# A change to a kernel

A Trainium2 kernel in raw Bass. Each change is traced through the code before it is run; then its result is given, and at the end why.

## The inputs

From the reference program:

~~~python
D_MODEL = 1024
BATCH = 1
SEQ = 1024
DEPTH = 1
CHUNK = 64
D_MLSTM = D_MODEL // 2
D_POOL = D_MODEL - D_MLSTM
N_HEADS = 4
HEAD_DIM = D_MLSTM // N_HEADS
CONV_WIDTH = 4
POOL_WINDOWS = (2, 4, 8, 16)
N_POOL_GROUPS = len(POOL_WINDOWS)
POOL_GROUP_DIM = D_POOL // N_POOL_GROUPS
N_EXPERT_GROUPS = 4
EXPERTS_PER_GROUP = 8
N_EXPERTS = N_EXPERT_GROUPS * EXPERTS_PER_GROUP
TOP_K = 2
D_EXPERT = D_MODEL // 2
MOE_BLOCK = 128
EPS = 1e-6
COL_U = 0
COL_V = COL_U + D_MLSTM
COL_O = COL_V + D_MLSTM
COL_I = COL_O + D_MLSTM
COL_F = COL_I + N_HEADS
COL_P = COL_F + N_HEADS
IN_COLS = COL_P + D_POOL
N_MIXERS = 3
N_HEADS_2 = 16
HEAD_DIM_2 = D_MODEL // N_HEADS_2
Q_BLOCK = 128
SG_CHUNK = 128
SG_WIDTH = D_MODEL
SG_GROUPS = 8
SG_GROUP_DIM = SG_WIDTH // SG_GROUPS
CONV_WIDTH_2 = 31
D_FF = 4 * D_MODEL
N_A = (DEPTH + 2) // N_MIXERS
N_B = (DEPTH + 1) // N_MIXERS
N_C = DEPTH // N_MIXERS
_drawn_inputs = setup_inputs
def setup_inputs(seed=0):
    out = dict(first_inputs(seed))
    for name, value in second_inputs(seed + 1).items():
        if name != "x":
            out[name + "_2"] = value
    return out
def setup_inputs(seed=0):
    import zlib
    import numpy as np
    out = dict(_drawn_inputs(seed))
    spreads = {}
    factors = {'b_igate': 200.0,
     'mlstm_norm_g': 3.845,
     'b_pool': 3.77,
     'b_router_group': 4.393,
     'b_router_expert': 4.141,
     'final_g': 2.733,
     'norm_mix_2': 7.982,
     'fox_q_norm_2': 8.0,
     'fox_k_norm_2': 8.0,
     'norm_mlp_2': 8.0}
    for name, (base, spread) in spreads.items():
        noise = np.random.default_rng([zlib.crc32(name.encode()), seed]).standard_normal(out[name].shape)
        drawn = base * np.exp(spread * noise) if base else spread * noise
        out[name] = jnp.asarray(drawn.astype(out[name].dtype))
    for name, factor in factors.items():
        out[name] = (out[name] * factor).astype(out[name].dtype)
    return out
~~~

## The kernel

This version passes the check below. Parts that the changes do not touch are left out, as marked.

~~~python
from contextlib import ExitStack
import concourse.bass as bass
from concourse import mybir
F32 = mybir.dt.float32
F32R = mybir.dt.float32r
I32 = mybir.dt.int32
U32 = mybir.dt.uint32
BF16 = mybir.dt.bfloat16
ALU = mybir.AluOpType
ACT = mybir.ActivationFunctionType
X = mybir.AxisListType.X
P = 128
S = 1024
D = 1024
TT = S // P
KT = D // P
HALF = 512
# ... lines 18 to 30 left out
HF = 16
DH = 64
PAIRS = HF // 2
FF = 4096
FB = FF // HALF
def build(nc, a, out):
    top = ExitStack()
    with top:
        def sbuf(ctx, name, shape, dt=F32):
            return ctx.enter_context(nc.sbuf_tensor(name, shape, dt))
        sems = []
        def phase(f, *more, free=True):
            def sem(name):
                sems.append(nc.alloc_semaphore(name))
                return sems[-1]
            f(nc, a, sbuf, sem, psum, bank, ident, ones, mhalf, mods, *more)
# ... lines 47 to 50 left out
        psum = top.enter_context(nc.psum_tensor("psum", [P, 8, HALF], F32))
        bank = [psum[:, i, :] for i in range(8)]
        ident = sbuf(top, "ident", [P, P])
        ones = sbuf(top, "ones", [P, P])
# ... lines 55 to 72 left out
def mixer(nc, a, sbuf, sem, psum, bank, ident, ones, mhalf, mods, x1_dram, moe_dram):
# ... lines 74 to 76 left out
    with ExitStack() as ctx:
# ... lines 78 to 86 left out
        with ExitStack() as c2:
# ... lines 88 to 135 left out
            with nc.Block() as block:
# ... lines 137 to 197 left out
                def _(pool):
                    pool.memset(bt[:], 0.0).then_inc(z, 1)
                    pool.memset(wg[:], 0.0).then_inc(z, 1)
                    pool.memset(ones[:], 1.0).then_inc(idm, 1)
                    pool.memset(ident[:], 0.0).then_inc(idm, 1)
                    pool.memset(mhalf[:], -0.5).then_inc(idm, 1)
                    pool.wait_ge(idm, 3)
                    pool.affine_select(out=ident[:], in_=ident[:], compare_op=ALU.not_equal, fill=1.0, base=0,
# ... lines 206 to 214 left out
                def _(act):
# ... lines 216 to 226 left out
                    def h_high(t):
                        act.wait_ge(s_tr, t + 1)
                        act.activation(hTh[:, :, t * P:(t + 1) * P], turned(t), ACT.Copy).then_inc(s_hh, 1)
                    def high(n):
# ... lines 231 to 236 left out
                        act.activation(wbh[:, n % 2], src, ACT.Copy).then_inc(s_hi, 1)
# ... lines 238 to 240 left out
                    def evac(n, hf):
# ... lines 242 to 247 left out
                        if kind in "uv":
                            ins = act.activation(uT[:, m, at], src, ACT.Copy)
                        elif kind == "p":
                            ins = act.activation(pp[:, m, at], src, ACT.Copy)
# ... lines 252 to 257 left out
                    def mod_row(b):
# ... lines 259 to 262 left out
                        act.activation(mrow, psum[0:1, 6:8, :].rearrange("p b n -> p (b n)"), ACT.Copy).then_inc(s_me, 1)
# ... lines 264 to 271 left out
                    act.activation(shift, psum[:, 0:2, :].rearrange("p b n -> p (b n)"), ACT.Copy).then_inc(s_shift, 1)
# ... lines 273 to 376 left out
                def _(pe):
                    def turn(t):
# ... lines 379 to 383 left out
                        for k in range(KT):
                            ins = pe.transpose(turned(t)[:, k, :], hrow[:, t % 2, k:D:KT], ident[:])
# ... lines 386 to 392 left out
                    def turn_values(m):
                        pe.wait_ge(ev, place[first["v"] + m, 1])
                        for b in range(2):
                            if m >= 1:
                                pe.wait_ge(s_vc, 2 * (m - 1) + b + 1)
                            for t in range(4):
                                at = (4 * b + t) * P
                                ins = pe.transpose(bank[4 + b][:, t * P:(t + 1) * P], uT[:, m, at:at + P], ident[:])
# ... lines 401 to 403 left out
                    pe.transpose(bank[7][:, 0:36], prow[:], ident[0:36, 0:36]).then_inc(pc, 1)
                    pe.wait_ge(s_f0, KT)
                    for q in range(2):
                        for hf in range(2):
                            ins = pe.matmul(bank[2 * q + hf], ones[:], acc[:, q, hf * HALF:(hf + 1) * HALF], start=True, stop=True)
# ... lines 409 to 425 left out
                    for n in range(2, NT):
# ... lines 427 to 430 left out
                        for b in range(len(later)):
                            if summed_in[b] == n:
# ... lines 433 to 435 left out
                                for hf in range(2):
                                    ins = pe.matmul(bank[6 + hf][0:1, :], ones[:, 0:1], acc[:, b % 2, hf * HALF:(hf + 1) * HALF], start=True, stop=True)
# ... lines 438 to 442 left out
        with ExitStack() as c2:
# ... lines 444 to 469 left out
            with ExitStack() as c3:
                ps2 = sbuf(c3, "pool_sums", [P, 2, POOL_PAD + S])
                fix = sbuf(c3, "pool_fix", [P, HM, 16])
                with nc.Block() as block:
# ... lines 474 to 479 left out
                    def _(pe):
# ... lines 481 to 496 left out
                        for t in range(TT):
                            if t in (4,):
                                pe.wait_ge(g2, 1)
                            ins = pe.transpose(bank[4][:, (t % 4) * P:(t % 4 + 1) * P], packed[:, t * P:(t + 1) * P], ident[:])
# ... lines 501 to 536 left out
                    def _(act):
                        n = 0
                        for h in range(HM):
                            for dst, sc in ((qT, P ** -0.5), (kT, 1.0)):
                                for hf in range(2):
                                    act.wait_ge(q1, n + 1)
                                    act.activation(dst[:, h, hf * HALF:(hf + 1) * HALF], bank[(n + 2) % 4][:], ACT.Copy, scale=sc).then_inc(q2, 1)
# ... lines 544 to 555 left out
                        for t in range(TT):
                            act.wait_ge(q1, n + 1)
                            act.activation(ktok[:, t], bank[(n + 2) % 4][:].rearrange("p (h e) -> p h e", h=HM), ACT.Copy).then_inc(q2, 1)
                            n += 1
                        for half in range(2):
                            act.wait_ge(rdy, half + 1)
                            act.activation(pk[:, 4 * half:4 * half + 4, :], bank[4][:].rearrange("p (t r) -> p t r", r=P), ACT.Copy).then_inc(g2, 1)
                        act.wait_ge(rdy, 3)
                        act.activation(aprb[:], bank[5][:, 0:HM * NC_].rearrange("p (h c) -> p h c", c=NC_), ACT.Copy).then_inc(g2, 1)
                        for n in range(8):
                            act.wait_ge(rdy, 4 + n)
                            act.activation(NM[:, n // 2, (n % 2) * HALF:(n % 2 + 1) * HALF], bank[6 + n % 2][:], ACT.Copy).then_inc(g2, 1)
# ... lines 568 to 615 left out
            with ExitStack() as c3:
# ... lines 617 to 634 left out
                with nc.Block() as block:
# ... lines 636 to 642 left out
                    def _(pe):
# ... lines 644 to 648 left out
                        def turn(i):
# ... lines 650 to 652 left out
                            pe.transpose(bank[6 + i % 2][:, 0:P], hn[:, i % 2, :], ident[:]).then_inc(s_tr, 1)
# ... lines 654 to 672 left out
                    def _(act):
                        def decay(i):
# ... lines 675 to 681 left out
                            act.activation(vw[:, i % 2, :], vaug[:, c, h, :], ACT.Copy, scale=pk[:, c, 96 + h:97 + h]).then_inc(s_vw, 1)
# ... lines 683 to 768 left out
        with ExitStack() as c2:
# ... lines 770 to 784 left out
            with nc.Block() as block:
# ... lines 786 to 813 left out
                def _(act):
                    for n, (hf, k) in enumerate(steps):
                        if hf == 0:
                            act.activation(yh[:, k, :], yT[:, k, :], ACT.Copy).then_inc(s_yh, 1)
# ... lines 818 to 822 left out
                        act.activation(woh[:, n % 3, :], wo[:, n % 3, :], ACT.Copy).then_inc(s_wh, 1)
# ... lines 824 to 860 left out
def moe(nc, a, sbuf, sem, psum, bank, ident, ones, mhalf, mods, x1_dram, normed_dram, slots_dram, moe_dram, x2_out):
    NG = EG + NE
    with ExitStack() as ctx:
# ... lines 864 to 879 left out
        with ExitStack() as c2:
# ... lines 881 to 888 left out
            s_w, s_sq, s_e, s_rs, s_xn, s_tr, s_ht, s_lg, s_lc, s_rows, s_gain, s_sc = [sem("g_" + n) for n in
# ... lines 890 to 892 left out
            with nc.Block() as block:
# ... lines 894 to 925 left out
                def _(dve):
                    def copy_logits(t):
                        dve.wait_ge(s_lg, t + 1)
# ... lines 929 to 941 left out
                    for t in range(TT):
                        if t + 1 < TT:
                            normed(t + 1)
                        if t >= 2:
                            dve.wait_ge(s_lg, t - 1)
# ... lines 947 to 954 left out
                def _(pe):
                    pe.wait_ge(s_w, 64)
                    def route(t):
# ... lines 958 to 962 left out
                        pe.matmul(bank[4 + t % 2][:, 0:NG], ones[0:1, :], br[:], start=False, stop=True).then_inc(s_lg, 1)
                    for t in range(TT):
# ... lines 965 to 967 left out
                        for g in range(2):
                            for k in range(4 * g, 4 * g + 4):
                                ins = pe.transpose(bank[g + 2 * (t % 2)][:, (k % 4) * P:(k % 4 + 1) * P], xn[:, t % 2, k:D:KT], ident[:])
# ... lines 971 to 974 left out
        with ExitStack() as c2:
# ... lines 976 to 1014 left out
            s_c, s_ex, s_m, s_rk, s_ch, s_sl, s_z, s_sc, s_ld = [sem("t_" + n) for n in
                ("consts", "exps", "member", "ranks", "chain", "slots", "zeroed", "scattered", "loaded")]
            s_go, s_be = sem("t_go"), sem("t_block_experts")
            with nc.Block() as block:
# ... lines 1019 to 1049 left out
                def _(act):
                    act.wait_ge(s_go, 1)
                    act.activation(gex[:], gex[:], ACT.Exp).then_inc(s_ex, 1)
                    act.wait_ge(s_go, 2)
                    act.activation(ed[:], ed[:], ACT.Exp).then_inc(s_ex, 1)
# ... lines 1055 to 1066 left out
                def _(dve):
# ... lines 1068 to 1103 left out
                    dve.wait_ge(s_ex, 2)
# ... lines 1105 to 1141 left out
        with ExitStack() as c2:
# ... lines 1143 to 1154 left out
            s_ix, s_tr, s_hh, s_hl = [sem("b_" + n) for n in ("index", "turned", "h_high", "h_low")]
            s_wh, s_wl, s_us = [sem("b_" + n) for n in ("w_high", "w_low", "w_used")]
            s_sg, s_gg, s_gt, s_gh, s_gl, s_ob = [sem("b_" + n) for n in ("silu", "gated", "gatedT", "g_high", "g_low", "out_copied")]
# ... lines 1158 to 1175 left out
            def split_high(act, kind, n, s, par, halves=(0, 1)):
                act.wait_ge(ld[kind], n * 16 + 16)
                for c in halves:
# ... lines 1179 to 1181 left out
                    act.activation(wh[:, par, half], raw[kind][:, half], ACT.Copy).then_inc(s_wh, 1)
# ... lines 1183 to 1187 left out
            with nc.Block() as block:
# ... lines 1189 to 1240 left out
                def _(pe):
                    pe.sem_inc(s_ob, 1)
                    def turn(u):
                        for k in range(KT):
                            ins = pe.transpose(bank[k // 4][:, (k % 4) * P:(k % 4 + 1) * P], xg[:, u, k:D:KT], ident[:])
# ... lines 1246 to 1254 left out
                    def turn_gated():
                        for j in range(JT):
                            ins = pe.transpose(bank[4][:, j * P:(j + 1) * P], gg[:, j:DE:JT], ident[:])
# ... lines 1258 to 1292 left out
                def _(act):
                    act.sem_inc(s_out[0], 16)
                    act.sem_inc(s_out[1], 16)
                    def high_h(m):
# ... lines 1297 to 1299 left out
                        act.activation(hTh[:].rearrange("p k t -> p (k t)"), turned, ACT.Copy).then_inc(s_hh, 1)
# ... lines 1301 to 1307 left out
                    def step(n, u, left):
# ... lines 1309 to 1311 left out
                        act.activation(gTh[:], bank[4].rearrange("p (j t) -> p j t", t=P), ACT.Copy).then_inc(s_gh, 1)
# ... lines 1313 to 1323 left out
                        act.activation(ob[:, u, 0:HALF], bank[5], ACT.Copy)
                        act.activation(ob[:, u, HALF:D], bank[6], ACT.Copy).then_inc(s_ob, 1)
# ... lines 1326 to 1360 left out
        with ExitStack() as c2:
# ... lines 1362 to 1368 left out
            s_fg, s_a, s_b, s_m, s_y, s_sq, s_e, s_rs, s_o = [sem("e_" + n) for n in ("gain", "first", "second", "gated", "residual", "square", "eps", "rstd", "out")]
            s_g = [[sem(f"e_gather{k}{u}") for u in range(4)] for k in range(2)]
            s_st = [sem("e_store0"), sem("e_store1")]
            with nc.Block() as block:
                @block.sync
                def _(sp):
                    sp.dma_start(fg[:], a["final_g"].rearrange("(o n) -> o n", o=1).to_broadcast([P, D])).then_inc(s_fg, 16)
                    sp.dma_start(grow[:], mods[GATE_F:GATE_F + 1, :].to_broadcast([P, D])).then_inc(s_fg, 16)
                    for t in range(TT):
                        sp.wait_ge(s_o, t + 1)
# ... lines 1379 to 1400 left out
                def _(act):
# ... lines 1402 to 1406 left out
                    for t in range(TT):
# ... lines 1408 to 1410 left out
                        act.activation(yy[:, t % 2, :], r0[:, t % 4, :], ACT.Copy, scale=gate2[:, t, 0:1]).then_inc(s_a, 1)
# ... lines 1412 to 1415 left out
                def _(dve):
                    def close(t):
# ... lines 1418 to 1420 left out
                        dve.scalar_tensor_tensor(xo[:, t % 2, :], x1[:, t, :], stat[:, t, 1:2], fg[:], ALU.mult, ALU.mult).then_inc(s_o, 1)
# ... lines 1422 to 1440 left out
def norm_turn(nc, ctx, tag, sbuf, sem, psum, ident, mhalf, gain_row, mods, scale_at, shift_at, hTh, hTl, src, src_dram, ahead=None):
# ... lines 1442 to 1453 left out
    with nc.Block() as block:
# ... lines 1455 to 1468 left out
        def _(act):
            def high(t):
                act.wait_ge(s_tr, t + 1)
                act.activation(hTh[:, :, t * P:(t + 1) * P], turned(t), ACT.Copy).then_inc(s_hi, 1)
# ... lines 1473 to 1510 left out
        def _(pe):
            for t in range(TT):
# ... lines 1513 to 1515 left out
                for k in range(KT):
                    ins = pe.transpose(turned(t)[:, k, :], xn[:, t % 2, k:D:KT], ident[:])
                ins.then_inc(s_tr, 1)
def attention(nc, a, sbuf, sem, psum, bank, ident, ones, mhalf, mods, x2_dram, f_dram, o_dram):
    w_pk = a["fox_w_in_2"][0].rearrange("(p k) n -> p k n", k=KT)
    with ExitStack() as outer:
        hTh = sbuf(outer, "fox_hT_high", [P, KT, S], F32R)
        hTl = sbuf(outer, "fox_hT_low", [P, KT, S], F32R)
        with ExitStack() as c2:
            xl = sbuf(c2, "fox_x_rows", [P, 2, D])
            norm_turn(nc, c2, "f", sbuf, sem, psum, ident, mhalf, a["norm_mix_2"], mods, 6 + SCALE_A, 6 + SHIFT_A, hTh, hTl, xl, x2_dram)
        with ExitStack() as c2:
# ... lines 1528 to 1533 left out
            with nc.Block() as block:
                @block.sync
                def _(sp):
                    sp.wait_ge(s_z, 1)
                    sp.dma_start(wf[:, :, 0:HF], w_pk[:, :, 3 * D:3 * D + HF]).then_inc(s_wf, 16)
                    sp.dma_start(fb[:], a["fox_b_f_2"][0].rearrange("(h o) -> h o", o=1)).then_inc(s_wf, 16)
                    sp.wait_ge(s_ch, 7)
                    sp.dma_start(f_dram, fr[:, 1, :]).then_inc(s_st, 16)
                    sp.wait_ge(s_st, 16)
                @block.gpsimd
                def _(pool):
                    pool.memset(wf[:], 0.0).then_inc(s_z, 1)
                @block.tensor
                def _(pe):
                    pe.wait_ge(s_wl, 1)
                    for hf in range(2):
                        at = slice(hf * HALF, (hf + 1) * HALF)
                        for k in range(KT):
                            ins = split_mm(pe, bank[4 + hf], (wfh[:, k, :], wfl[:, k, :]), (hTh[:, k, at], hTl[:, k, at]), k == 0, k == KT - 1)
                        ins.then_inc(s_f, 1)
                @block.scalar
                def _(act):
                    act.wait_ge(s_wf, 32)
                    act.activation(wfh[:], wf[:], ACT.Copy).then_inc(s_wh, 1)
                    act.wait_ge(s_ch, 3)
                    act.activation(fr[:, 1, :], fr[:, 1, :], ACT.Exp, scale=-1.0).then_inc(s_ch, 1)
                    act.wait_ge(s_ch, 4)
                    act.activation(fr[:, 1, :], fr[:, 1, :], ACT.Ln, bias=1.0).then_inc(s_ch, 1)
                @block.vector
                def _(dve):
                    dve.wait_ge(s_wh, 1)
                    dve.tensor_tensor(wfl[:], wf[:], wfh[:].bitcast(F32), ALU.subtract).then_inc(s_wl, 1)
                    for hf in range(2):
                        dve.wait_ge(s_f, hf + 1)
                        dve.tensor_scalar(fr[:, 0, hf * HALF:(hf + 1) * HALF], bank[4 + hf][0:HF, :], fb[:], None, ALU.add).then_inc(s_ch, 1)
                    dve.wait_ge(s_ch, 2)
                    dve.scalar_tensor_tensor(fr[:, 1, :], fr[:, 0, :], -1.0, fr[:, 0, :], ALU.mult, ALU.max).then_inc(s_ch, 1)
                    dve.wait_ge(s_ch, 5)
                    dve.scalar_tensor_tensor(fr[:, 2, :], fr[:, 0, :], 0.0, fr[:, 1, :], ALU.min, ALU.subtract).then_inc(s_ch, 1)
                    dve.wait_ge(s_ch, 6)
                    dve.tensor_tensor_scan(fr[:, 1, :], fr[:, 2, :], fr[:, 2, :], 0.0, ALU.add, ALU.bypass).then_inc(s_ch, 1)
        with ExitStack() as c2:
            W3 = 3 * P
            QUADS = TT // 2
            NG = PAIRS * 2 * QUADS
            NT = PAIRS * TT
            NB = NT // 2
            w = sbuf(c2, "w_qkv", [P, KT // 2, W3])
            wh = sbuf(c2, "w_qkv_high", [P, KT, W3], F32R)
            wl = sbuf(c2, "w_qkv_low", [P, KT, W3], F32R)
            qs = sbuf(c2, "q_stacked", [P, 2, 2, S], F32R)
            kh = sbuf(c2, "k_high_twice", [P, 2, 2, S], F32R)
            kl = sbuf(c2, "k_low", [P, 2, 2, S], F32R)
            va = sbuf(c2, "v_high_low", [P, 2, TT, 4 * DH], F32R)
            qk = sbuf(c2, "qk_rows", [P, 4, 2 * P])
            sq = sbuf(c2, "qk_square", [P, 2, 2 * P])
            ss = sbuf(c2, "qk_sums", [P, 2, 8])
            F = sbuf(c2, "forget_sums", [P, 2, S])
            pb = [sbuf(c2, f"probs{g}", [P, (4 * g + 3) * P]) for g in range(4)]
# ... lines 1593 to 1598 stand in the diff
            gq = sbuf(c2, "qk_gain", [P, 3])
            mone = sbuf(c2, "minus_one", [P, 1])
            mn = sbuf(c2, "row_min", [P, 8])
            rs = sbuf(c2, "row_sum", [P, 8])
            rows = (slice(0, DH), slice(DH, P))
            s_gain, s_gn, s_c = sem("a_gain"), sem("a_gain_scaled"), sem("a_consts")
# ... lines 1605 to 1611 stand in the diff
            s_f = [sem("a_F0"), sem("a_F1")]
# ... lines 1613 to 1618 stand in the diff
            steps = range(-STEPS, NY)
            def where(n):
                i, r = divmod(n, 2 * QUADS)
                return i, r // QUADS, r % QUADS
            def group_at(y):
                n, b = blocks[y + AHEAD] if 0 <= y + AHEAD < NY else (None, 1)
                return n if b == 0 else None
            def left_at(y):
                n, b = blocks[y - 1] if y >= 1 else (None, None)
# ... lines 1628 to 1636 stand in the diff
            def batch_at(y):
                q = tile_at(y) if y >= -STEPS else None
                return q // 2 if q is not None and q % 2 == 1 else None
            z_block, z_batch = {}, {}
            for y in steps:
                if 0 <= y + 1 < NY:
                    z_block[blocks[y + 1]] = len(z_block) + len(z_batch)
                if batch_at(y - 2) is not None:
                    z_batch[batch_at(y - 2)] = len(z_block) + len(z_batch)
            holds = {z: ("block", y_block[nb]) for nb, z in z_block.items()} | {z: ("batch", m) for m, z in z_batch.items()}
            def probs(n, u):
                g = n % QUADS
                start = 0 if u == 0 else (2 * g + 1) * P
                return pb[g][:, start:start + (2 * g + 1 + u) * P]
            with nc.Block() as block:
                @block.sync
                def _(sp):
                    def weights(m):
                        i, c = divmod(m, 2)
                        if m >= 1:
                            sp.wait_ge(s_wl, m)
                        for g in range(3):
                            sp.dma_start(w[:, :, g * P:(g + 1) * P], w_pk[:, 4 * c:4 * c + 4, g * D + i * P:g * D + (i + 1) * P]).then_inc(s_w, 16)
                    def forget(i, h):
                        if i >= 1:
                            sp.wait_ge(s_add, 16 * (i - 1) + 8 * h + 8)
                        sp.dma_start(F[:, h, :], f_dram[2 * i + h:2 * i + h + 1, :].to_broadcast([P, S])).then_inc(s_f[h], 16)
                    weights(0)
                    for r in range(2):
                        for n, name in enumerate(("fox_q_norm_2", "fox_k_norm_2")):
                            sp.dma_start(gq[rows[r], n:n + 1], a[name][0].rearrange("(d o) -> d o", o=1)).then_inc(s_gain, 16)
                    weights(1)
                    forget(0, 0)
                    forget(0, 1)
                    for m in range(2, 5):
                        weights(m)
                    for i in range(PAIRS):
                        if i + 1 < PAIRS:
                            forget(i + 1, 0)
                            forget(i + 1, 1)
                        for m in (2 * i + 5, 2 * i + 6):
                            if m < 2 * PAIRS:
                                weights(m)
                        sp.wait_ge(s_o, 8 * i + 8)
                        sp.dma_start(o_dram[i * P:(i + 1) * P, :], o[:]).then_inc(s_st, 16)
                    sp.wait_ge(s_st, 16 * PAIRS)
                @block.gpsimd
                def _(pool):
                    pool.memset(cf[:], 0.0).then_inc(s_c, 1)
                    pool.memset(mone[:], -1.0).then_inc(s_c, 1)
                    pool.memset(kl[:].bitcast(F32), 0.0).then_inc(s_c, 1)
                    pool.tensor_copy(idb[:], ident[:]).then_inc(s_c, 1)
                    pool.wait_ge(s_c, 4)
                    pool.affine_select(out=cf[:], in_=cf[:], compare_op=ALU.is_ge, fill=-NEG, base=0,
                                       pattern=[[-1, P]], channel_multiplier=1).then_inc(s_c, 1)
                    pool.wait_ge(s_c, 5)
                    pool.tensor_copy(cm[:], cf[:]).then_inc(s_c, 1)
                    def root(m):
                        pool.wait_ge(s_ss, m + 1)
                        pool.tensor_scalar(ss[:, m % 2, :], ss[:, m % 2, :], 1.0 / DH, EPS, ALU.mult, ALU.add).then_inc(s_e, 1)
                        pool.wait_ge(s_e, m + 1)
                        pool.tensor_tensor(ss[:, m % 2, :], ss[:, m % 2, :], mhalf[:].to_broadcast([P, 8]), ALU.pow).then_inc(s_rq, 1)
                    def share(j):
                        n, u = divmod(j, 2)
# ... lines 1701 to 1707 stand in the diff
                        if group_at(y - 1) is not None:
                            for u in range(2):
                                share(2 * group_at(y - 1) + u)
                @block.tensor
                def _(pe):
                    pe.wait_ge(s_c, 6)
                    def project(q, k):
                        i, t = divmod(q, TT)
                        at = slice(t * P, (t + 1) * P)
                        if k == 0 and q >= 1:
                            pe.wait_ge(s_raw, q)
                            pe.wait_ge(s_vl, q)
                        if k % 4 == 0:
                            pe.wait_ge(s_wl, 2 * i + k // 4 + 1)
                        ins = split_mm(pe, bank[4][:, 0:W3], (hTh[:, k, at], hTl[:, k, at]), (wh[:, k, :], wl[:, k, :]), k == 0, k == KT - 1)
                        if k % 4 == 3:
                            ins.then_inc(s_pj, 1)
                    def logits(n, u):
                        i, h, g = where(n)
                        t, j = 2 * g + u, 2 * n + u
                        b = 2 * (j % 2)
                        if u == 0:
                            pe.wait_ge(s_bh, 4 * i + g + 1)
                            pe.wait_ge(s_bl, 4 * i + g + 1)
                        if j >= 2:
                            pe.wait_ge(s_add, j - 1)
                        width = (t + 1) * P
                        at = slice(t * P, width)
                        for c in range(0, width, HALF):
                            m = min(HALF, width - c)
                            pe.matmul(bank[b + c // HALF][:, 0:m], qs[:, i % 2, h, at], kh[:, i % 2, h, c:c + m], start=True, stop=False)
                            pe.matmul(bank[b + c // HALF][:, 0:m], qs[:, i % 2, h, at], kl[:, i % 2, h, c:c + m], start=False, stop=c + m < width)
                        pe.matmul(bank[b + c // HALF][:, m - P:m], idb[:], cm[:], start=False, stop=True).then_inc(s_lg, 1)
                    def bank_left(z):
                        if z >= 2:
                            kind, at = holds[z - 2]
                            pe.wait_ge(s_hi if kind == "block" else s_bh, at + 1)
                            pe.wait_ge(s_lo if kind == "block" else s_bl, at + 1)
                    def turn_probs(n, b):
                        i, h, g = where(n)
# ... lines 1748 to 1754 stand in the diff
                                    continue
                                at = (s % 2) * 2 * P + (u * P if s <= 2 * g else 0)
                                ins = pe.transpose(bank[5 + z % 2][:, at:at + P], probs(n, u)[:, s * P:(s + 1) * P], ident[:])
                        ins.then_inc(s_t, 1)
                    def weigh(n, b):
                        i, h, g = where(n)
                        y = y_block[n, b]
                        if b == 0 and n >= 1:
                            pe.wait_ge(s_o, n)
                        pe.wait_ge(s_lo, y + 1)
                        for s in (2 * b, 2 * b + 1):
                            v = va[:, i % 2, s, 2 * DH * h:2 * DH * (h + 1)]
                            if s <= 2 * g:
                                out_, at = bank[7][:, 0:2 * P], slice((s % 2) * 2 * P, (s % 2 + 1) * 2 * P)
                            else:
                                out_, at = bank[7][:, P:2 * P], slice(2 * P, 3 * P)
# ... lines 1771 to 1776 stand in the diff
                        pe.wait_ge(s_qn, m + 1)
                        for x in range(2):
                            for u in range(2):
                                ins = pe.transpose(bank[5 + z % 2][:, (2 * x + u) * P:(2 * x + u + 1) * P], qk[:, 2 * (m % 2) + u, x * P:(x + 1) * P], ident[:])
                        ins.then_inc(s_t, 1)
                    for y in steps:
                        if 0 <= y + 1 < NY:
                            turn_probs(*blocks[y + 1])
                        if group_at(y) is not None:
                            logits(group_at(y), 0)
                            logits(group_at(y), 1)
                        for q, k in products_at(y):
                            project(q, k)
                        if y >= 0:
                            weigh(*blocks[y])
                        if batch_at(y - 2) is not None:
                            turn_batch(batch_at(y - 2))
                @block.scalar
                def _(act):
                    def high_weights(m):
                        i, c = divmod(m, 2)
                        act.wait_ge(s_w, 48 * (m + 1))
                        if i >= 1:
                            act.wait_ge(s_pj, 2 * (TT * i - 1) + c + 1)
                        act.activation(wh[:, 4 * c:4 * c + 4, :], w[:], ACT.Copy).then_inc(s_wh, 1)
                    def exp(j):
                        n, u = divmod(j, 2)
                        act.wait_ge(s_add, j + 1)
                        act.activation(probs(n, u), probs(n, u), ACT.Exp, scale=-1.0, bias=mn[:, j % 8:j % 8 + 1],
                                       accum_out=rs[:, j % 8:j % 8 + 1]).then_inc(s_ex, 1)
                    def high_probs(n, b):
                        z, y = z_block[n, b], y_block[n, b]
                        width = HALF if b < n % QUADS else 3 * P
                        act.wait_ge(s_t, z + 1)
                        if y >= 2:
                            act.wait_ge(s_pv, y - 1)
# ... lines 1813 to 1830 stand in the diff
                            act.wait_ge(s_ss, m)
                        act.activation(sq[:], qk[:, 2 * (m % 2):2 * (m % 2) + 2, :], ACT.Square).then_inc(s_sq, 1)
                    def high_batch(m):
                        i, c = divmod(m, 4)
                        z = z_batch[m]
                        at = slice(2 * c * P, 2 * (c + 1) * P)
                        src = bank[5 + z % 2]
                        act.wait_ge(s_t, z + 1)
                        for h in range(2):
                            act.activation(qs[rows[h], i % 2, h, at], src[rows[h], 0:2 * P], ACT.Copy, scale=gq[rows[h], 2:3])
                            act.activation(kh[rows[h], i % 2, h, at], src[rows[h], 2 * P:HALF], ACT.Copy, scale=gq[rows[h], 1:2])
                            ins = act.activation(kh[rows[1 - h], i % 2, h, at], src[rows[h], 2 * P:HALF], ACT.Copy, scale=gq[rows[h], 1:2])
                        ins.then_inc(s_bh, 1)
                    high_weights(0)
                    high_weights(1)
                    act.wait_ge(s_gn, 1)
                    for y in steps:
                        if 0 <= y + 1 < NY:
                            high_probs(*blocks[y + 1])
                        if left_at(y) is not None:
                            copy_out(left_at(y))
                        if group_at(y - 1) is not None:
                            exp(2 * group_at(y - 1))
                            exp(2 * group_at(y - 1) + 1)
                        if batch_at(y - 3) is not None:
                            high_batch(batch_at(y - 3))
                        if y % STEPS == BUSY and y // STEPS + 2 < PAIRS:
                            high_weights(2 * (y // STEPS + 2))
                            high_weights(2 * (y // STEPS + 2) + 1)
                        if tile_at(y) is not None:
                            rows_out(tile_at(y))
                        if batch_at(y) is not None:
                            square(batch_at(y))
                    copy_out(NG - 1)
                @block.vector
                def _(dve):
                    def low_weights(m):
                        c = m % 2
                        dve.wait_ge(s_wh, m + 1)
                        dve.tensor_tensor(wl[:, 4 * c:4 * c + 4, :], w[:], wh[:, 4 * c:4 * c + 4, :].bitcast(F32), ALU.subtract).then_inc(s_wl, 1)
                    def forgotten(j):
                        n, u = divmod(j, 2)
                        i, h, g = where(n)
                        width = (2 * g + u + 1) * P
                        if u == 0 and g == 0:
                            dve.wait_ge(s_f[h], 16 * (i + 1))
                        if n >= QUADS and u == 0:
                            dve.wait_ge(s_t, z_block[n - QUADS, g] + 1)
                        dve.wait_ge(s_lg, j + 1)
                        b = 2 * (j % 2)
                        dve.tensor_tensor_reduce(probs(n, u), psum[:, b:b + 2, :].rearrange("p b n -> p (b n)")[:, 0:width], F[:, h, 0:width],
                                                 1.0, -NEG, ALU.add, ALU.min, mn[:, j % 8:j % 8 + 1]).then_inc(s_add, 1)
                    def low_probs(n, b):
                        z, y = z_block[n, b], y_block[n, b]
                        width = HALF if b < n % QUADS else 3 * P
                        dve.wait_ge(s_hi, y + 1)
                        dve.tensor_tensor(pTl[:, y % 2, 0:width], bank[5 + z % 2][:, 0:width], pTh[:, y % 2, 0:width].bitcast(F32), ALU.subtract).then_inc(s_lo, 1)
                    def add_out(n):
# ... lines 1889 to 1895 stand in the diff
                        v = va[:, i % 2, t, :].rearrange("p (a d) -> p a d", d=DH)
                        dve.tensor_tensor(v[:, 1:3, :], bank[4][:, 2 * P:W3].rearrange("p (h d) -> p h d", d=DH), v[:, 0:4:3, :].bitcast(F32), ALU.subtract).then_inc(s_vl, 1)
                    def sums(m):
                        dve.wait_ge(s_sq, m + 1)
                        if m >= 2:
                            dve.wait_ge(s_qn, m - 1)
                        dve.tensor_reduce(ss[:, m % 2, :], sq[:].rearrange("p t (x d) -> p (t x) d", d=DH), X, ALU.add).then_inc(s_ss, 1)
                    def normed(m):
                        dve.wait_ge(s_rq, m + 1)
                        at = qk[:, 2 * (m % 2):2 * (m % 2) + 2, :].rearrange("p t (x d) -> p (t x) d", d=DH)
                        dve.tensor_tensor(at, at, ss[:, m % 2, :].unsqueeze(2).to_broadcast([P, 8, DH]), ALU.mult).then_inc(s_qn, 1)
                    def low_batch(m):
                        i, c = divmod(m, 4)
                        z = z_batch[m]
                        at = slice(2 * c * P, 2 * (c + 1) * P)
                        src = bank[5 + z % 2]
                        dve.wait_ge(s_bh, m + 1)
                        for h in range(2):
                            dve.scalar_tensor_tensor(qs[rows[1 - h], i % 2, h, at], src[rows[h], 0:2 * P], gq[rows[h], 2:3],
                                                     qs[rows[h], i % 2, h, at].bitcast(F32), ALU.mult, ALU.subtract)
                            ins = dve.scalar_tensor_tensor(kl[rows[h], i % 2, h, at], src[rows[h], 2 * P:HALF], gq[rows[h], 1:2],
                                                           kh[rows[h], i % 2, h, at].bitcast(F32), ALU.mult, ALU.subtract)
                        ins.then_inc(s_bl, 1)
                    dve.wait_ge(s_gain, 64)
                    dve.tensor_scalar(gq[:, 2:3], gq[:, 0:1], -DH ** -0.5, None, ALU.mult).then_inc(s_gn, 1)
                    dve.wait_ge(s_gn, 1)
                    low_weights(0)
                    low_weights(1)
                    for y in steps:
                        if 0 <= y + 1 < NY:
                            low_probs(*blocks[y + 1])
                        if left_at(y) is not None:
                            add_out(left_at(y))
                        if batch_at(y - 2) is not None:
                            normed(batch_at(y - 2))
                        if group_at(y) is not None:
                            forgotten(2 * group_at(y))
                            forgotten(2 * group_at(y) + 1)
                        if batch_at(y - 1) is not None:
                            sums(batch_at(y - 1))
                        if batch_at(y - 3) is not None:
                            low_batch(batch_at(y - 3))
                        if y % STEPS == BUSY and y // STEPS + 2 < PAIRS:
                            low_weights(2 * (y // STEPS + 2))
                            low_weights(2 * (y // STEPS + 2) + 1)
                        if tile_at(y) is not None:
                            v_low(tile_at(y))
                    add_out(NG - 1)
def fox_out(nc, a, sbuf, sem, psum, bank, ident, ones, mhalf, mods, x2_dram, o_dram, x3):
    with ExitStack() as c2:
        ld = {m: sbuf(c2, "fox_out_" + m, [P, 2, S]) for m in ("o", "w")}
        hi = {m: sbuf(c2, "fox_out_" + m + "_high", [P, KT, S], F32R) for m in ("o", "w")}
        lo = {m: sbuf(c2, "fox_out_" + m + "_low", [P, KT, S], F32R) for m in ("o", "w")}
        mix = sbuf(c2, "fox_mix", [P, 2, HALF])
        grow = sbuf(c2, "fox_gate_row", [P, D])
        src = {"o": o_dram.rearrange("(k p) n -> p k n", p=P), "w": a["fox_w_out_2"][0].rearrange("(k p) n -> p k n", p=P)}
        s_ld = {m: [sem("p_load_" + m + "0"), sem("p_load_" + m + "1")] for m in ld}
        s_x, s_hi, s_lo, s_m, s_g, s_r = [sem("p_" + n) for n in ("x2", "high", "low", "mm", "gated", "residual")]
        with nc.Block() as block:
# ... lines 1955 to 1964 left out
            def _(act):
                for k in range(KT):
                    for m in ("o", "w"):
                        act.wait_ge(s_ld[m][k % 2], 16 * (k // 2 + 1))
                        act.activation(hi[m][:, k, :], ld[m][:, k % 2, :], ACT.Copy).then_inc(s_hi, 1)
            @block.tensor
            def _(pe):
                def product(j, b, k):
                    t, hf = divmod(j, 2)
                    rows, at = slice(t * P, (t + 1) * P), slice(hf * HALF, (hf + 1) * HALF)
                    return split_mm(pe, bank[b], (hi["o"][:, k, rows], lo["o"][:, k, rows]), (hi["w"][:, k, at], lo["w"][:, k, at]), k == 0, k == KT - 1)
# ... lines 1976 to 2002 left out
def mlp(nc, a, sbuf, sem, psum, bank, ident, ones, mhalf, mods, x3, hTh, hTl, out):
# ... lines 2004 to 2006 left out
    with ExitStack() as c2:
# ... lines 2008 to 2017 left out
        with ExitStack() as c3:
            norm_turn(nc, c3, "n", sbuf, sem, psum, ident, mhalf, a["norm_mlp_2"], mods, 6 + SCALE_F, 6 + SHIFT_F, hTh, hTl, x3, None, first_weights)
# ... lines 2020 to 2029 left out
        s_h, s_rl, s_sq, s_gh, s_gl, s_o, s_r = [sem("h_" + n) for n in ("hidden", "relu", "squared", "g_high", "g_low", "out", "residual")]
# ... lines 2031 to 2037 left out
        with nc.Block() as block:
# ... lines 2039 to 2055 left out
            def _(pe):
                pe.sem_inc(s_h, 1)
                pe.sem_inc(s_o, 1)
                def products(n, u, last):
# ... lines 2060 to 2068 left out
                    for j in range(NO):
# ... lines 2070 to 2078 left out
                        ins.then_inc(s_o, 1)
                over_blocks(pe, products)
            @block.scalar
            def _(act):
                act.sem_inc(s_rl, 4)
                def high1(n, u):
                    act.wait_ge(l1, n * 16 + 16)
                    act.activation(w1h[:, u], w1[:], ACT.Copy).then_inc(s_w1h, 1)
                def step(n, u, last):
                    act.wait_ge(s_w2s, n + 1)
                    act.wait_ge(s_o, n * NO + 1)
                    act.activation(w2h[:], w2[:], ACT.Copy).then_inc(s_w2h, 1)
                    for g in range(5):
# ... lines 2092 to 2095 left out
                        if g >= 1:
                            m, hf = groups[g - 1]
                            act.wait_ge(s_sq, n * 4 + g + 2)
                            act.activation(gTh[:, m, hf * HALF:(hf + 1) * HALF], gf[:, (g - 1) % 2, :], ACT.Copy).then_inc(s_gh, 1)
# ... lines 2100 to 2104 left out
            def _(dve):
# ... lines 2106 to 2113 left out
                def step(n, u, last):
# ... lines 2115 to 2128 left out
                    for j in range(NO):
# ... lines 2130 to 2133 left out
                        dve.wait_ge(s_o, n * NO + j + 2)
# ... lines 2135 to 2153 left out
~~~

## The check

Each version is built for the chip and then run in the instruction-level simulator with its race detector on. The run must end, and the outputs must be finite and agree with the reference within bounds. A version can fail by a data race, a semaphore race, a deadlock, NaN or inf, wrong values, a read of memory that it has not written, or a refusal by the build. The simulator fills memory that was never written with NaN and refuses most reads of bytes that still belong to an earlier tile.

## Change 1, to the kernel above

~~~diff
--- before.py
+++ after.py
@@ -1593,6 +1593,7 @@
             pTh = sbuf(c2, "probsT_high", [P, 2, HALF], F32R)
             pTl = sbuf(c2, "probsT_low", [P, 2, HALF], F32R)
             o = sbuf(c2, "outT", [P, S])
+            dg = sbuf(c2, "recip_diagonal", [P, 2, 2 * P])
             idb = sbuf(c2, "ident_bf16", [P, P], BF16)
             cm = sbuf(c2, "causal_bf16", [P, P], BF16)
             cf = sbuf(c2, "causal_float", [P, P])
@@ -1605,7 +1606,8 @@
             s_w, s_wh, s_wl = sem("a_w_loaded"), sem("a_w_high"), sem("a_w_low")
             s_pj, s_raw, s_vh, s_vl = sem("a_projected"), sem("a_qk_rows"), sem("a_v_high"), sem("a_v_low")
             s_sq, s_ss, s_e, s_rq, s_qn = sem("a_square"), sem("a_sums"), sem("a_eps"), sem("a_rstd"), sem("a_qk_normed")
-            s_lg, s_add, s_ex, s_rc, s_p = sem("a_logits"), sem("a_forgotten"), sem("a_exp"), sem("a_recip"), sem("a_probs")
+            s_lg, s_add, s_ex, s_rc, s_dg = sem("a_logits"), sem("a_forgotten"), sem("a_exp"), sem("a_recip"), sem("a_diagonal")
+            s_rb, s_oa = sem("a_recip_rows"), sem("a_out_summed")
             s_t, s_hi, s_lo, s_pv = sem("a_turned"), sem("a_probs_high"), sem("a_probs_low"), sem("a_pv")
             s_bh, s_bl = sem("a_batch_high"), sem("a_batch_low")
             s_oc, s_o, s_st = sem("a_out_copied"), sem("a_out_added"), sem("a_out_stored")
@@ -1613,6 +1615,8 @@
             STEPS = 20
             AHEAD = 4
             BUSY = 18
+            parts = ((0, 4, 8), (0, 4, 8), (0, 3, 6, 8), (0, 4, 8), (0, 4, 8), (0, 3, 6, 8), (0, 4, 8), (0, 4, 8))
+            shares = [(t, range(a_, b_)) for t in range(TT) for a_, b_ in zip(parts[t], parts[t][1:])]
             blocks = [(n, b) for n in range(NG) for b in range(n % QUADS + 1)]
             NY = len(blocks)
             y_block = {nb: y for y, nb in enumerate(blocks)}
@@ -1628,9 +1632,10 @@
                 return n if n is not None and b == n % QUADS else None
             def products_at(y):
                 i, c = y // STEPS + 1, y % STEPS
-                if i >= PAIRS:
+                if i >= PAIRS or c >= BUSY:
                     return []
-                return [(TT * i + K // KT, K % KT) for K in range(KT * TT * c // BUSY, min(KT * TT, KT * TT * (c + 1) // BUSY))]
+                t, ks = shares[c]
+                return [(TT * i + t, k) for k in ks]
             def tile_at(y):
                 done = [q for q, k in products_at(y) if k == KT - 1]
                 return done[0] if done else None
@@ -1701,7 +1706,9 @@
                         pool.wait_ge(s_ex, j + 1)
                         pool.tensor_tensor(rs[:, j % 8:j % 8 + 1], rs[:, j % 8:j % 8 + 1], mone[:], ALU.pow).then_inc(s_rc, 1)
                         pool.wait_ge(s_rc, j + 1)
-                        pool.tensor_scalar(probs(n, u), probs(n, u), rs[:, j % 8:j % 8 + 1], None, ALU.mult).then_inc(s_p, 1)
+                        if n >= 2 and u == 0:
+                            pool.wait_ge(s_rb, n - 1)
+                        pool.tensor_scalar(dg[:, n % 2, u * P:(u + 1) * P], ident[:], rs[:, j % 8:j % 8 + 1], None, ALU.mult).then_inc(s_dg, 1)
                     for y in steps:
                         if batch_at(y - 1) is not None:
                             root(batch_at(y - 1))
@@ -1748,7 +1755,7 @@
                         z = z_block[n, b]
                         bank_left(z)
                         if b == 0:
-                            pe.wait_ge(s_p, 2 * n + 2)
+                            pe.wait_ge(s_ex, 2 * n + 2)
                         for s in (2 * b, 2 * b + 1):
                             for u in range(2):
                                 if s > 2 * g + u:
@@ -1771,6 +1778,9 @@
                             pe.matmul(out_, v, pTh[:, y % 2, at], start=s == 0, stop=False)
                             ins = pe.matmul(out_, v, pTl[:, y % 2, at], start=False, stop=s == 2 * g + 1)
                         ins.then_inc(s_pv, 1)
+                        if b == g:
+                            pe.wait_ge(s_dg, 2 * n + 2)
+                            pe.matmul(bank[7][:, 2 * P:HALF], ones[:], dg[:, n % 2, :], start=True, stop=True).then_inc(s_rb, 1)
                     def turn_batch(m):
                         z = z_batch[m]
                         bank_left(z)
@@ -1813,18 +1823,18 @@
                         act.activation(pTh[:, y % 2, 0:width], bank[5 + z % 2][:, 0:width], ACT.Copy).then_inc(s_hi, 1)
                     def copy_out(n):
                         i, h, g = where(n)
-                        act.wait_ge(s_pv, y_block[n, g] + 1)
+                        act.wait_ge(s_rb, n + 1)
                         if g == 0 and h == 0 and i >= 1:
                             act.wait_ge(s_st, 16 * i)
                         act.activation(o[rows[h], 2 * g * P:2 * (g + 1) * P], bank[7][rows[1 - h], 0:2 * P], ACT.Copy).then_inc(s_oc, 1)
                     def rows_out(q):
                         i, t = divmod(q, TT)
                         act.wait_ge(s_pj, 2 * q + 2)
+                        act.activation(va[:, i % 2, t, :].rearrange("p (a d) -> p a d", d=DH)[:, 0:4:3, :],
+                                       bank[4][:, 2 * P:W3].rearrange("p (h d) -> p h d", d=DH), ACT.Copy).then_inc(s_vh, 1)
                         if q >= 4:
                             act.wait_ge(s_t, z_batch[q // 2 - 2] + 1)
                         act.activation(qk[:, q % 4, :], bank[4][:, 0:2 * P], ACT.Copy).then_inc(s_raw, 1)
-                        act.activation(va[:, i % 2, t, :].rearrange("p (a d) -> p a d", d=DH)[:, 0:4:3, :],
-                                       bank[4][:, 2 * P:W3].rearrange("p (h d) -> p h d", d=DH), ACT.Copy).then_inc(s_vh, 1)
                     def square(m):
                         act.wait_ge(s_raw, 2 * m + 2)
                         if m >= 1:
@@ -1889,7 +1899,9 @@
                         i, h, g = where(n)
                         at = slice(2 * g * P, 2 * (g + 1) * P)
                         dve.wait_ge(s_oc, n + 1)
-                        dve.tensor_tensor(o[rows[h], at], o[rows[h], at], bank[7][rows[h], 0:2 * P], ALU.add).then_inc(s_o, 1)
+                        dve.tensor_tensor(o[rows[h], at], o[rows[h], at], bank[7][rows[h], 0:2 * P], ALU.add).then_inc(s_oa, 1)
+                        dve.wait_ge(s_oa, n + 1)
+                        dve.tensor_tensor(o[rows[h], at], o[rows[h], at], bank[7][rows[h], 2 * P:HALF], ALU.mult).then_inc(s_o, 1)
                     def v_low(q):
                         i, t = divmod(q, TT)
                         dve.wait_ge(s_vh, q + 1)
~~~

### Trace

1. Hunks in order.
 - `dg`: a new SBUF buffer, fp32 [128, 2, 256], 2048 bytes per partition.
 - Semaphores: `s_p` goes; `s_dg`, `s_rb`, `s_oa` come.
 - `parts`/`shares`: new tables of 8 tiles and their k ranges, used by `products_at`.
 - Pool `share`: scales `ident` into `dg` instead of scaling `probs`.
 - PE `turn_probs`: waits on `s_ex`, not `s_p`.
 - PE `weigh`: a new matmul into bank 7, columns 256:512.
 - ACT `copy_out`: waits on `s_rb`. ACT `rows_out`: the `va` copy now precedes the `qk` copy.
 - DVE `add_out`: add, then a multiply from bank 7.

2. Space in bytes.
 - hTh+hTl 65536, w 6144, wh+wl 24576, qs+kh+kl+va 65536, qk 4096, sq 2048, ss 64, F 8192: 176192.
 - pb is (3+7+11+15)·512 = 18432; pTh, pTl, o 12288; dg 2048; idb, cm, cf 1024; small ones 80: 210064.
 - ident and ones add 1024, giving 211088 before `mhalf` and padding.
 - About 208 KiB is 212992. It fits by roughly 1.9 KiB; any further top-level buffers are in lines left out.

3. Arithmetic of the new normalisation.
 - `dg[p, u*P+c]` is `ident[p,c]` times 1/rowsum of query p. With `ones[:]` stationary, every output row holds the reciprocal of query u·128+c.
 - Bank 7 columns 0:256 are also indexed u·128+c, so `o *= bank[7][rows[h], 2*P:HALF]` scales the right queries.
 - Exponentials stay at or below 1 because of the row minimum bias.
 - Both matmul operands are fp32. Each DVE instruction has only one PSUM input. Pool touches only SBUF. Legal.

4. Does `start=True` on the new matmul destroy the sum in columns 0:256? It clears bits over the bank, not data (the Trainium skill, PSUM page). It is issued only at `b == g`, after the s=2g+1 matmul with `stop`. The next group's first matmul starts afresh behind `pe.wait_ge(s_o, n)`, and `s_o` now follows the multiply. Bank 7 readers are ordered: `s_rb` n+1, then `s_oc`, then `s_oa`, then `s_o`. The sum survives.

5. `dg` reuse: group n uses slot n%2. `pool.wait_ge(s_rb, n - 1)` means matmuls 0..n-2 are complete, exactly the slot's last reader. For n=2 the value is 1. Closed.

6. Does losing `s_p` expose `rs[:, j%8]`, which exp(j) overwrites after Pool read it for j-8?
 - exp for group n runs at y = B-3, with B = y_block[n,0]. `copy_out(n-4)` runs one step after that group's last block.
 - The three groups between total at least 6 blocks, so `copy_out(n-4)` is at or before B-6, earlier on ACT.
 - It waits `s_rb` n-3, behind PE's `s_dg` 2(n-4)+2, hence behind Pool's reads.
 - `probs` itself is guarded by `s_ex` before transposing and `s_t` before rewriting. Both hold.

7. Can Pool stall the pipeline?
 - The worst case is group n with g=1: the preceding group has one block, so `share(2n)` at Pool step B-3 waits for PE's last block of n-2 at step B-2.
 - Before that weigh, PE needs transposes behind `s_ex`, projections behind `s_raw`/`s_vl`, and batch transposes no later than step B-3.
 - That batch's `root` ran at Pool step B-4. DVE `normed` at step B-2 needs the root at Pool step B-3, issued before `share`. No cycle.

8. The shares.
 - Six tiles with two parts and two with three make 18 = BUSY; c=18, 19 return [].
 - Tiles finish at c = 1, 3, 6, 8, 10, 13, 15, 17. For (0,3,6,8) the `s_pj` increments still fall at k=3 and 7, two per tile.
 - Batches form at c=3, 8, 13, 17, and turn at c=5, 10, 15, 19.
 - `rows_out` of tile 4 at c=10 waits on batch 0, turned at 5; tile 2 of the next pair at c=6 waits on batch 3, turned at 19. No cyclic wait.

9. `rows_out` reorder, `va` side: the write now precedes the `s_t` wait. Is the reader of pair i-2 finished? The first write for pair i is at c=1; `copy_out` of the last group of pair i-2 ran at c=0 on ACT, behind `s_rb`. Ordered.

10. `rows_out` reorder, bank 4 side.
 - Formerly the `qk` copy came first and the `va` copy, which increments `s_vh`, second; `v_low` waits `s_vh` q+1, so DVE read bank 4 after both ACT reads.
 - Now the `va` copy increments `s_vh` first. For q=0, `dve.wait_ge(s_vh, 1)` opens, and DVE reads `bank[4][:, 2 * P:W3]`.
 - ACT meanwhile issues `act.activation(qk[:, q % 4, :], bank[4][:, 0:2 * P], ACT.Copy)`, with no wait at all for q<4.
 - Nothing puts one before the other: `v_low` does not wait on `s_raw`, and ACT does not wait on `s_vl`.
 - Columns are disjoint, but it is the same 2 KiB bank on all 128 partitions. The Trainium skill's PSUM page says ScalarE read with VectorE read on one bank and quadrant raises a collision, at disjoint columns too, and that readers get wrong data.
 - Later q repeat it; if the `s_t` wait is already met, the timing is the same.

11. Does any later line close step 10? PE's next tile waits `s_raw` q and `s_vl` q, which orders only PE's write after both reads. The two reads stay unordered against each other for all 64 tiles.

12. Weighing: space, arithmetic, slots, `rs` reuse and Pool's waits close. The one open fault is the ACT and DVE reads of bank 4, unordered from the first tile. Both are reads, so a checker that counts only pairs with a write would let it through, and then the version would pass. By the bank rule, the forecast is a PSUM bank conflict, met first at tile 0.

Verdict before the run: it fails with a data race (chance of passing: 46 in 100).

### Result

The version failed with a data race.

~~~text
PsumBankConflict: PSUM bank conflict (core 0): DVE READ(psum) and the earlier Activation READ(psum) both use PSUM bank 4, partitions 0-31, and nothing orders them: the earlier instruction is Activation instruction #753 and engine DVE is only synchronized with Activation instructions through #752.
Prior Instruction I-13184 : ACT Activation out=[dt.float32@qk_rows_set:[[1024, 128], [1, 256]]] in=[dt.float32@psum_set+2048:[[4096, 128], [1, 256]], 0, 1, 0] func=ActivationFunctionType.Copy  update:S[a_qk_rows]++1
Current Instruction I-14674 : DVE TensorTensor wait:S[a_v_high]>=1 out=[dt.float32r@v_high_low_set+64:[[4096, 128], [1, 128]]] in=[dt.float32@psum_set+2304:[[4096, 128], [1, 128]], dt.float32@v_high_low_set:[[4096, 128], [192, 2], [1, 64]]] op=AluOpType.subtract  update:S[a_v_low]++1
~~~

## Trying a fix

Step 10 found this. The DVE TensorTensor is `v_low`, released by `a_v_high`>=1. Activation #753 is the `qk` copy that updates `a_qk_rows`, and DVE has seen only #752, the `va` copy. `v_low` must also wait for `s_raw`, which keeps the new order in `rows_out`.

~~~diff
--- before.py
+++ after.py
@@ -1906,4 +1906,5 @@
                         i, t = divmod(q, TT)
                         dve.wait_ge(s_vh, q + 1)
+                        dve.wait_ge(s_raw, q + 1)
                         v = va[:, i % 2, t, :].rearrange("p (a d) -> p a d", d=DH)
                         dve.tensor_tensor(v[:, 1:3, :], bank[4][:, 2 * P:W3].rearrange("p (h d) -> p h d", d=DH), v[:, 0:4:3, :].bitcast(F32), ALU.subtract).then_inc(s_vl, 1)
~~~

`s_raw` reaches q+1 only after tile q's second ACT read of bank 4, so DVE reads last, for every tile. The new wait also inherits the `s_t` wait of `rows_out`. Tile 4 finishes at c=10 and its batch turns at c=5; the other tiles have at least five steps too, so no cycle appears. Bank 7 readers are chained by `s_oc` and `s_oa`. A fault hidden behind the first, or a bound on values, remains the risk. Chance of passing: 88 in 100.

The patched version passed the check.

The run confirms that `v_low`, released by `s_raw` as well, passes; the patched version was not run on a chip. The patch cures the fault and keeps the early `va` copy. It gives up the early `v_low`, which from q=4 on again follows the `s_t` wait, and leaves the `s_vh` wait redundant. A wait on `s_vl` before the `qk` copy would order the pair the other way; no run tested that.

## Why change 1 failed

Two engines' accesses to one PSUM bank and quadrant need an order, reads against reads and disjoint columns included. The rule comes from the checker's message and from the Trainium skill's PSUM page, which measured overlapping ScalarE and VectorE reads raising `PSUM_COLLISION` and returning wrong data. A chip could therefore return wrong data here; the failing version was not run on one. Before the change, `s_vh` came from the later of the two ACT reads, so one wait covered both.

The trace in hindsight. Steps 10 and 11 decided it, and both hold: the first named the reads and the missing `s_raw` wait, the second found that PE's waits do not order them. The result settles step 12's doubt: the checker counts two reads as a conflict.

Step 2 leaned on left-out lines for other top-level buffers. The patched version keeps `dg`, builds and passes, so space, `dg` reuse and the waits raised no complaint in the simulator.

To carry over. When two accesses to one PSUM bank and quadrant on an engine are reordered, check which of them carries the increment that releases another engine's access there. If it comes from the first, the second needs its own order against the other engine's access, even where all are reads of disjoint columns: for example, the other engine also waits for the second, or the second waits for the other engine's access.
